# A change to a kernel

A Trainium2 kernel in raw Bass. Each change is traced through the code before it is run; then its result is given, and at the end why.

## The inputs

From the reference program:

~~~python
D_MODEL = 1024
BATCH = 1
SEQ = 256
DEPTH = 4
N_MIXERS = 3
N_MEM = 256
GRID_W = 64
HEAD_DIM = 64
ROPE_THETA = 10000.0
LN_EPS = 1e-5
RMS_EPS = 1e-6
MASK_VALUE = -1e30
FNET_GROUPS = 4
GQA_Q_HEADS = D_MODEL // HEAD_DIM
GQA_KV_HEADS = GQA_Q_HEADS // 4
Q_BLOCK = 128
DIL_PAIRS = ((128, 1), (512, 4), (2048, 16))
DIL_GROUPS = len(DIL_PAIRS)
DIL_HEADS = D_MODEL // HEAD_DIM
DIL_WIDTH = DIL_GROUPS * DIL_HEADS * HEAD_DIM
MEM_HEADS = 4
MEM_WIDTH = MEM_HEADS * HEAD_DIM
BRANCH_WIDTH = D_MODEL
INNER = BRANCH_WIDTH + MEM_WIDTH
TAIL = INNER + MEM_WIDTH
COLS_A = TAIL
COLS_B = GQA_Q_HEADS * HEAD_DIM + 2 * GQA_KV_HEADS * HEAD_DIM + TAIL
COLS_C = 3 * DIL_WIDTH + TAIL
N_LAYERS_A = (DEPTH + 2) // 3
N_LAYERS_B = (DEPTH + 1) // 3
N_LAYERS_C = DEPTH // 3
DEEPNORM_ALPHA = (2.0 * DEPTH) ** 0.25
DEEPNORM_BETA = (8.0 * DEPTH) ** -0.25
DEPTH_2 = 2
CHUNK = 128
D_MIX = D_MODEL
GMLP_HEADS = 4
GMLP_HEAD_DIM = 64
GMLP_W = GMLP_HEADS * GMLP_HEAD_DIM
SSD_HEADS = 6
def setup_inputs(seed=0):
    out = dict(first_inputs(seed))
    for name, value in second_inputs(seed + 1).items():
        if name != "x":
            out[name + "_2"] = value
    return out
def setup_inputs(seed=0):
    import zlib
    import numpy as np
    out = dict(_drawn_inputs(seed))
    spreads = {}
    factors = {'mem': 2.999,
     'w_mem_kv': 2.778,
     'q_norm_g': 8.0,
     'k_norm_g': 8.0,
     'gmlp_v_norm_g_2': 21.351,
     'gmlp_b_s_2': 8.0,
     'ssd_conv_b_2': 2.865,
     'ssd_norm_g_2': 4.023,
     'mla_q_norm_g_2': 8.0,
     'mla_kv_norm_g_2': 8.0,
     'final_norm_g_2': 22.465,
     'norm_mlp_g_2': 2.864}
    for name, (base, spread) in spreads.items():
        noise = np.random.default_rng([zlib.crc32(name.encode()), seed]).standard_normal(out[name].shape)
        drawn = base * np.exp(spread * noise) if base else spread * noise
        out[name] = __import__('jax').numpy.asarray(drawn.astype(out[name].dtype))
    for name, factor in factors.items():
        out[name] = (out[name] * factor).astype(out[name].dtype)
    return out
~~~

## The kernel

This version passes the check below. Parts that the changes do not touch are left out, as marked.

~~~python
from contextlib import ExitStack
import numpy as np
import concourse.bass as bass
from concourse import mybir
F32 = mybir.dt.float32
F32R = mybir.dt.float32r
I32 = mybir.dt.int32
ACT = mybir.ActivationFunctionType
ALU = mybir.AluOpType
AX = mybir.AxisListType
P = 128
S = 256
NB = S // P
D = 1024
# ... lines 15 to 47 left out
RAW_SLOTS = 3
SPLIT_SLOTS = 3
# ... lines 50 to 53 left out
CONST_AT = {}
def constants():
    t = token_order()
    parts = []
    def put(name, a):
# ... lines 59 to 61 left out
        CONST_AT[name] = (sum(x.shape[1] for x in parts), a.shape[1])
        parts.append(a)
    put("ident", np.eye(P))
# ... lines 65 to 80 left out
    put("axial_cos", np.concatenate([rc, cc], 1))
# ... lines 82 to 96 left out
    n_kept = sum(x.shape[1] for x in parts)
# ... lines 98 to 100 left out
    return np.ascontiguousarray(np.concatenate(parts, 1).astype(np.float32)), n_kept
def build(nc, A, out):
    _, n_kept = constants()
    with ExitStack() as ctx:
        def sb(name, shape, dt=F32):
            return ctx.enter_context(nc.sbuf_tensor(name, shape, dt))
        w_raw = sb("w_raw", [P, RAW_SLOTS, UNIT])
        w_hi = sb("w_hi", [P, SPLIT_SLOTS, UNIT], F32R)
        w_lo = sb("w_lo", [P, SPLIT_SLOTS, UNIT], F32R)
# ... lines 110 to 113 left out
        const = sb("const", [P, n_kept])
# ... lines 115 to 119 left out
        mkT = mem_kv[:, 0, :].rearrange("p (a m) -> p a m", a=2)
        mv = mem_kv[:, 1, :].rearrange("p (b n) -> p b n", b=NB)
        N_COL_A, N_COL_B = 80, 106
        col_a = sb("col_a", [P, N_COL_A])
# ... lines 124 to 132 left out
        bank = [ctx.enter_context(nc.psum_tensor(f"bank{i}", [P, 512], F32)) for i in range(8)]
        def K(name):
            at, n = CONST_AT[name]
            return const[:, at:at + n]
        ident = K("ident")
        class Steps:
            def __init__(self, name):
                self.sem = ctx.enter_context(nc.semaphore(name))
# ... lines 141 to 199 left out
        split_hi = Steps("split_hi")
        z_gated = Steps("z_gated")
        state_in = Steps("state_in")
        mixer_out = Steps("mixer_out")
        row_out = Steps("row_out")
        vector_step = Steps("vector_step")
# ... lines 206 to 211 stand in the diff
        rows_b_loaded = ctx.enter_context(nc.semaphore("rows_b_loaded"))
        ws_loaded = ctx.enter_context(nc.semaphore("ws_loaded"))
        gf_loaded = ctx.enter_context(nc.semaphore("gf_loaded"))
        stored = ctx.enter_context(nc.semaphore("stored"))
        units = []
        unit_done = {}
# ... lines 218 to 229 left out
        x_in = view(0, NB, D)
        mem_in = view(4096, NB, D)
        const_once = view(6144, 4 * HALF)
        rows_a = arena[0:N_COL_A, 7300:7300 + P]
# ... lines 234 to 264 left out
        tables_at = CONST_AT["dft_tok"][0]
        decay = const[:, tables_at:tables_at + NB * SSD_H * P].rearrange("p (i t) -> p i t", t=P)
# ... lines 267 to 270 left out
        assert CONST_AT["mla_cos"][0] >= tables_at + NB * SSD_H * P
# ... lines 272 to 284 left out
        def ln_cols(i):
            if i == 0:
                return col_a[:, 0:8], col_a[:, 8:16]
            return col_a[:, 16 + 8 * (i - 1):24 + 8 * (i - 1)], col_a[:, 48 + 8 * (i - 1):56 + 8 * (i - 1)]
# ... lines 289 to 302 left out
        block = ctx.enter_context(nc.Block())
# ... lines 304 to 309 left out
        C_EARLY_GATES = (4, 0, 1, "qm")
        C_PAIRS = [("d", 0, b) for b in range(NB)] + [("d", 1, b) for b in range(NB)] + [("d", 2, b) for b in range(NB)] + [("d", 3, b) for b in range(NB)]
# ... lines 312 to 352 left out
        def _(pe):
            def unit(source):
# ... lines 355 to 357 left out
                slot, (_, kts, n) = u % SPLIT_SLOTS, source
# ... lines 359 to 363 left out
            def hT(k, b=None):
                cols = slice(0, S) if b is None else slice(b * P, (b + 1) * P)
                return h_hi[:, k, cols], h_lo[:, k, cols]
            def rT(k, b=None):
                cols = slice(0, S) if b is None else slice(b * P, (b + 1) * P)
                return r_hi[:, k, cols], r_lo[:, k, cols]
# ... lines 370 to 381 left out
            def feature_major(key, b, source, act, reader=act_read, hidden=None, between=None):
# ... lines 383 to 387 left out
                _, kts, n = source
# ... lines 389 to 401 left out
            def token_major(keys, banks, sources, act, reader=act_read, hidden=None, opened=True, closed=True, between=None):
# ... lines 403 to 408 left out
                for s, source in enumerate(sources):
                    u, w = unit(source)
                    _, kts, n = source
# ... lines 412 to 428 left out
            def transposes(key, b, ins, reader, width=P):
# ... lines 430 to 433 left out
                for n, a in enumerate(ins):
                    i = nc.tensor.transpose(o[0:a.shape[1], n * width:n * width + P], a, ident)
                i.then_inc(product_done.sem, product_done.next(key))
            def hidden_from_rows(L, b0):
                for b in range(NB):
                    for j in range(4):
                        if b == 0:
                            pe.wait_ge(rows_normal.sem, rows_normal.at((L, 0, j // 2)))
                            if b0 + j in left:
                                pe.wait_ge(*left[b0 + j])
                            left[b0 + j] = tiles_read.after((L, "zt", j))
                        elif j < 2:
                            pe.wait_ge(rows_normal_v.sem, rows_normal_v.at(L))
                        else:
                            pe.wait_ge(rows_normal.sem, rows_normal.at((L, 1, 1)))
                        for m in range(2):
                            k = 2 * j + m
                            i = nc.tensor.transpose(bank[b0 + j][:, m * S + b * P:m * S + (b + 1) * P], z[:, b, k * P:(k + 1) * P], ident)
                        if b == NB - 1:
                            i.then_inc(product_done.sem, product_done.next((L, "zt", j)))
            def turn_rows(L, b, js=range(4)):
                for j in js:
# ... lines 456 to 462 left out
                    left[n_b] = (tiles_scaled if b == 0 and j != 1 else tiles_read).after((L, "zt", b, j))
                    for k in (2 * j, 2 * j + 1):
                        i = nc.tensor.transpose(bank[n_b][:, k % 2 * P:(k % 2 + 1) * P], z[:, b, k * P:(k + 1) * P], ident)
                    i.then_inc(product_done.sem, product_done.next((L, "zt", b, j)))
            def turn_last(L, b, js):
                for j in js:
# ... lines 469 to 472 left out
                    if b == 0:
                        if 4 + j in left:
                            pe.wait_ge(*left[4 + j])
                        left[4 + j] = (tiles_scaled if j % 2 else tiles_read).after((L, "zt", j))
                    for m in range(2):
                        k = 2 * j + m
                        i = nc.tensor.transpose(bank[4 + j][:, m * S + b * P:m * S + (b + 1) * P], z[:, b, k * P:(k + 1) * P], ident)
                    if b == 1:
                        i.then_inc(product_done.sem, product_done.next((L, "zt", j)))
            def turn_x(L, j):
                pe.wait_ge(*left[4 + j])
                left[4 + j] = act_read.after(("x", j))
                for b in range(NB):
                    for m in range(2):
                        i = nc.tensor.transpose(bank[4 + j][:, b * S + m * P:b * S + (m + 1) * P], tile_place(j)[:, m * S + b * P:m * S + (b + 1) * P], ident)
# ... lines 488 to 510 left out
            def stream_tiles(L, added, n):
                for j in (2 * n, 2 * n + 1):
                    if 4 + j in left:
                        pe.wait_ge(*left[4 + j])
                    left[4 + j] = tiles_read.after((L, "zt", j))
                    for b in range(NB):
                        pe.wait_ge(dve_read.sem, dve_read.at((*added, n, b)))
                        for m in range(2):
                            k = 2 * j + m
                            i = nc.tensor.transpose(bank[4 + j][:, m * S + b * P:m * S + (b + 1) * P], x[:, b, k * P:(k + 1) * P], ident)
                    i.then_inc(product_done.sem, product_done.next((L, "zt", j)))
# ... lines 522 to 534 left out
            def out_unit(L, i, n, k0, kts, bs=range(NB), turned=None):
                if bs[0] == 0:
                    open_unit[L, n, k0] = unit(rows_of(A["w_out"][i], k0 * P, kts, n * 512, 512))
                u, w = open_unit[L, n, k0]
                for b in bs:
                    for k in range(kts):
                        if n == 0 and b == 0 and k % 2 == 0:
                            pe.wait_ge(r_ready.sem, r_ready.at((L, (k0 + k) // 2)))
                        m = mm3(bank[2 * n + b][:, :], rT(k0 + k, b), [a[:, k, :] for a in w], False, k0 + k == 7)
                        if turned is not None and k == 1:
                            turned(L, 0, (0, 1))
                    if k0 == 4:
                        m.then_inc(product_done.sem, product_done.next((L, "wo", n, b)))
                    elif b == NB - 1:
# ... lines 549 to 554 stand in the diff
                           [mem_in[:, b, k * P:(k + 1) * P] for k in (2 * j, 2 * j + 1) for b in range(NB)], r_ready)
            pe.wait_ge(rows_a_loaded, 16 * ROW_A_DMAS)
# ... lines 557 to 566 stand in the diff
            left[5] = act_read.after(("mem", "v"))
            o = bank[5]
            for b in range(NB):
                for k in range(KT):
# ... lines 571 to 576 stand in the diff
                    pe.wait_ge(rows_b_loaded, 16 * ROW_B_DMAS)
                    if 2 in left:
                        pe.wait_ge(*left[2])
                    left[2] = act_read.after(("cols", "b"))
                    nc.tensor.transpose(bank[2][:, 0:N_COL_B], rows_b, ident[0:N_COL_B, 0:N_COL_B])\
                        .then_inc(product_done.sem, product_done.next(("cols", "b")))
                if kind == "a":
                    w = A["w_in_a"][j]
                    def spectrum():
                        if j == 0:
                            pe.wait_ge(consts_loaded, 32)
# ... lines 588 to 614 left out
                    def pair_scores(q):
                        if q == 0:
                            pe.wait_ge(act_read.sem, act_read.at((L, "qm")))
# ... lines 618 to 621 left out
                        for b in range(NB):
                            for par in range(2):
                                rows = slice(64 * par, 64 * par + 64)
                                i = nc.tensor.matmul(bank[4 + par][:, b * S:(b + 1) * S], qmT[rows, q, b * P:(b + 1) * P], mkT[rows, q, :], start=True, stop=True)
# ... lines 626 to 633 left out
                    def pair_values(q):
# ... lines 635 to 640 left out
                        for k in range(2):
                            for par in range(2):
                                i = nc.tensor.matmul(bank[B_OUT_BANK][64 * par:64 * par + 64, q * S:(q + 1) * S], mv[:, k, (2 * q + par) * DH:(2 * q + par + 1) * DH],
# ... lines 644 to 649 left out
                    feature_major((L, "qm"), A_QM_BANK[j], rows_of(w, 0, KT, INNER, MEM_W), hT, hidden=L if j == 0 else None)
# ... lines 651 to 677 left out
                elif kind == "b":
                    w = A["w_in_b"][0]
# ... lines 680 to 707 left out
                    def pair_scores(q):
                        kind, p = B_PAIRS[q]
                        if q == 0:
                            pe.wait_ge(act_read.sem, act_read.at((L, "qm")))
# ... lines 712 to 718 left out
                        for b in range(NB):
                            for par in range(2):
                                rows = slice(64 * par, 64 * par + 64)
                                qT_, kT_ = (b_qmT[rows, p, :], mkT[rows, p, :]) if kind == "m" else (bqT[rows, p, :], bkT[rows, p // 2, :])
# ... lines 723 to 799 left out
                else:
# ... lines 801 to 848 left out
                    def pair_scores(q):
                        kind, p, b = C_PAIRS[q]
                        if kind == "m":
                            if p == 0:
                                pe.wait_ge(gate_read.sem, gate_read.at((L, "qm")))
# ... lines 854 to 873 left out
                    def pair_turned(q):
                        for par in range(2):
                            pe.wait_ge(probs_scaled.sem, probs_scaled.at((L, q, par)))
                            pr = c_slot(q, par)
                            cols = [b * S + k * P for k in range(2) for b in range(NB)] if C_PAIRS[q][0] == "m" else [k * P for k in range(4)]
# ... lines 879 to 992 left out
            for l in range(2):
# ... lines 994 to 1161 left out
                def mix_out(n, kh, bs=range(NB)):
                    if bs[0] == 0:
                        open_unit[L, n, kh] = unit(rows_of(A["w_out_2"][l], kh * 512, 4, n * 512, 512))
# ... lines 1165 to 1239 left out
                def up(e):
                    for u in range(2):
                        feature_major((L, "up", e, u), (2 * e + u) % 4,
                                      rows_of(A["mlp_w1_2"][l], 0, KT, (2 * e + u) * 256, 256), hT,
                                      hidden=(L, "mlp") if e + u == 0 else None,
                                      between=(lambda: stream_tiles((L, "mlp"), (L, "wo"), 1)) if e + u == 0 else None)
                def down(e):
                    for u in range(2):
                        pe.wait_ge(r_ready.sem, r_ready.at((L, "up", e, u)))
                    for n in range(2):
                        token_major([(L, "dn", n, b) for b in range(NB)], [4 + 2 * n, 5 + 2 * n],
                                    [rows_of(A["mlp_w2_2"][l], e * 512, 4, n * 512, 512)],
# ... lines 1252 to 1260 left out
        def _(sp):
            def load_unit(u):
                source, kts, n = units[u]
                dst = w_raw[:, u % RAW_SLOTS, 0:kts * n].rearrange("p (k n) -> p k n", k=kts)
                if len(source.shape) == 3:
                    sp.dma_start(dst, source).then_inc(w_loaded[u % RAW_SLOTS], 16)
                else:
# ... lines 1268 to 1284 stand in the diff
                a = A[nm]
                flat = a.rearrange("l n -> (l n)") if len(a.shape) == 2 else a.rearrange("l k n -> (l k n)")
                n = flat.shape[0] // P
                sp.dma_start(rows_b[at:at + n, :], flat.rearrange("(k p) -> k p", p=P)).then_inc(rows_b_loaded, 16)
                at += n
            at = 0
            for nm in ("q_norm_g", "k_norm_g", "gmlp_v_norm_g_2", "ssd_dt_bias_2", "ssd_a_log_2", "ssd_d_2"):
                flat = A[nm].rearrange("l n -> (l n)")
                n = flat.shape[0]
                sp.dma_start(row[:, at:at + n], flat.partition_broadcast(P)).then_inc(rows_b_loaded, 16)
                at += n
# ... lines 1296 to 1301 stand in the diff
                        sp.dma_start(ws_raw, A["gmlp_w_s_2"][l].rearrange("h t s -> t h s")).then_inc(ws_loaded, 16)
            sp.wait_ge(product_done.sem, product_done.at(("d1", "co", 1)))
            sp.dma_start(gf, A["final_norm_g_2"].partition_broadcast(P)).then_inc(gf_loaded, 16)
            for b in range(NB):
                sp.wait_ge(row_out.sem, row_out.at(b))
                sp.dma_start(out[0, b * P:(b + 1) * P, :], z[:, b, :]).then_inc(stored, 16)
            sp.wait_ge(stored, 16 * NB)
        @block.gpsimd
        def _(pool):
            at = 0
            for a in (A["ln_in_g"], A["ln_in_b"], A["ln_g"], A["ln_b"]):
# ... lines 1313 to 1317 left out
        def _(act):
            def round_unit(u):
                _, kts, n = units[u]
                act.wait_ge(w_loaded[u % RAW_SLOTS], 16 * sum(len(units[n][0].shape) - 2 for n in range(u % RAW_SLOTS, u + 1, RAW_SLOTS)))
                if u >= SPLIT_SLOTS:
                    act.wait_ge(product_done.sem, product_done.at(unit_done[u - SPLIT_SLOTS]))
                nc.scalar.activation(w_hi[:, u % SPLIT_SLOTS, 0:kts * n], w_raw[:, u % RAW_SLOTS, 0:kts * n], ACT.Copy).then_inc(w_rounded.sem, w_rounded.next(u))
            def round_weights(key, ahead=SPLIT_SLOTS):
                for u in range(w_rounded.made, min(N_UNITS, product_done.unit[key] + 1 + ahead)):
                    round_unit(u)
            def evac(key, dst, src, func=ACT.Copy, scale=1.0, bias=0.0, ahead=SPLIT_SLOTS):
                round_weights(key, ahead)
                act.wait_ge(product_done.sem, product_done.at(key))
                args = {} if func == ACT.Copy else {"bias": bias}
                nc.scalar.activation(dst, src, func, scale=scale, **args).then_inc(act_read.sem, act_read.next(key))
            def flat2(a):
                return a.rearrange("p a b -> p (a b)")
            def hidden_hi(L, nxt, tiles, tiles_there):
                for j in range(4):
                    act.wait_ge(tiles_there.sem, tiles_there.at((L, "zt", j)))
                    nc.scalar.activation(flat2(h_hi[:, 2 * j:2 * j + 2, :]), tiles[:, j % 2, :], ACT.Copy)\
# ... lines 1339 to 1341 left out
            def half_hi(nxt, b, j, there):
                act.wait_ge(there.sem, there.made if there is tiles_scaled else there.at((L, "zt", b, j)))
# ... lines 1344 to 1348 left out
            def spectrum(L, j, g):
                round_weights((L, "f1", g, 0), 1)
# ... lines 1351 to 1354 left out
            def hidden_halves_hi(L, nxt, gain, shift):
                fourier = nxt[0] == "a"
                normal_rows(L, 0, 0)
                for j in (0, 2, 3):
# ... lines 1359 to 1361 left out
                    act.wait_ge(product_done.sem, product_done.at((L, "zt", 0, j)))
# ... lines 1363 to 1366 left out
                    ins.then_inc(tiles_scaled.sem, tiles_scaled.next((L, "zt", 0, j)))
                    half_hi(nxt, 0, j, tiles_scaled)
                    if j == 0:
                        half_hi(nxt, 0, 1, tiles_read)
                        round_weights((L, "zt", 1, 0), 1)
                if fourier:
                    normal_rows(L, 1, 0)
                    normal_rows(L, 1, 1)
                for j in range(4):
                    if fourier:
# ... lines 1377 to 1400 stand in the diff
                    evac(("cols", "b"), col_b[:], bank[2][:, 0:N_COL_B])
                if kind == "a":
                    def pair_exp(q):
                        round_weights((L, "s", q, 1), SPLIT_SLOTS - 1)
                        for par in range(2):
                            act.wait_ge(product_done.sem, product_done.at((L, "s", q, par)))
                            act.wait_ge(row_max.sem, row_max.at((L, q, par)))
# ... lines 1408 to 1412 left out
                    def pair_turned(q):
                        for par in range(2):
                            if q:
                                act.wait_ge(product_done.sem, product_done.at((L, "o", q - 1)))
                            evac((L, "t", q, par), probT[:, par, :], bank[B_TURN_BANK[par]][:, :], ahead=1)
                    def gate_silu(u):
                        round_weights((L, "gate", u), SPLIT_SLOTS - 1)
                        act.wait_ge(product_done.sem, product_done.at((L, "gate", u)))
                        nc.scalar.activation(flat2(gate[:, 2 * u:2 * u + 2, :]), bank[A_GATE_BANK[u]][:, :], ACT.Silu).then_inc(gate_read.sem, gate_read.next((L, "gate", u)))
                        round_weights((L, "gate", u))
                    evac((L, "qm"), flat2(qmT), bank[A_QM_BANK[j]][:, :], scale=0.125)
# ... lines 1424 to 1434 left out
                elif kind == "b":
                    def tokens(c):
                        for b in range(NB):
                            round_weights((L, "p", c, b), 1)
# ... lines 1439 to 1444 left out
                        round_weights((L, "p", c, 1))
                    def turn_q(t0):
                        for t in (t0, t0 + 1):
                            evac((L, "qt", t), flat2(bqT[:, 2 * t:2 * t + 2, :]), bank[B_TURN_BANK[t % 2]][:, :], scale=0.125, ahead=1)
                    def heads(q):
                        if 2 <= q < len(B_PAIRS) + 2:
                            for par in range(2):
                                round_weights((L, "t", q - 2, par), 0)
                                if q >= 3:
                                    act.wait_ge(product_done.sem, product_done.at(b_out_key(L, q - 3)))
                                evac((L, "t", q - 2, par), probT[:, par, :], bank[B_TURN_BANK[par]][:, :], ahead=0)
                        if q < len(B_PAIRS):
                            round_weights((L, "s", q, 1), SPLIT_SLOTS - 1)
# ... lines 1458 to 1468 left out
                    def gate_raw(u, b, func=ACT.Copy):
                        round_weights((L, "gate", u), 1)
                        act.wait_ge(product_done.sem, product_done.at((L, "gate", u)))
                        nc.scalar.activation(flat2(gate[:, 2 * u:2 * u + 2, :]), bank[b][:, :], func).then_inc(gate_read.sem, gate_read.next((L, "gate", u)))
                    def silu(u):
                        act.wait_ge(gate_read.sem, gate_read.at((L, "gate", u + 1)))
                        nc.scalar.activation(flat2(gate[:, 2 * u:2 * u + 4, :]), flat2(gate[:, 2 * u:2 * u + 4, :]), ACT.Silu).then_inc(gate_ready.sem, gate_ready.next((L, u)))
                    tokens(2)
                    tokens(0)
                    evac((L, "qm"), flat2(b_qmT), bank[1][:, :], scale=0.125, ahead=1)
                    heads(0)
                    for t in range(2):
                        evac((L, "kt", t), flat2(bkT[:, 2 * t:2 * t + 2, :]), bank[B_TURN_BANK[t]][:, :], ahead=1)
# ... lines 1482 to 1501 left out
                    round_weights((L, "t", 8, 1))
                    heads(11)
                else:
                    def pair_exp(q):
                        kind, _, _ = C_PAIRS[q]
                        round_weights((L, "s", q, 1), 0)
# ... lines 1508 to 1533 left out
                    def pair_turned(q):
                        round_weights((L, "t", q, 0), 0)
                        for par in range(2):
                            if q:
                                act.wait_ge(product_done.sem, product_done.at(c_out_key(L, q - 1)))
                            evac((L, "t", q, par), probT[:, par, :], bank[C_TURN_BANK[par]][:, :], ahead=0)
                    def turn(c, g):
                        for t in range(2):
                            evac((L, "xt", c, g, t), flat2((ckT if t else cqT)[:, g, 2 * (c % 2):2 * (c % 2) + 2, :]),
                                 bank[C_TURN_BANK[t]][:, :], scale=1.0 if t else 0.125, ahead=1)
                    def heads(*at, turned=None):
                        q = C_STEP.get(at)
                        if q is not None:
                            if q >= 1:
                                pair_turned(q - 1)
                            round_weights((L, "s", q, 1))
                            pair_exp(q)
                        if turned is not None:
                            if q is None:
                                round_weights((L, "xt", *turned, 0), SPLIT_SLOTS - 1)
                            turn(*turned)
                            round_weights((L, "xt", *turned, 1))
                        if q is not None:
                            pair_scaled(q)
                    def gate_raw(u, b):
                        round_weights((L, "gate", u), 1)
                        act.wait_ge(product_done.sem, product_done.at((L, "gate", u)))
                        nc.scalar.activation(flat2(gate[:, 2 * u:2 * u + 2, :]), bank[b][:, :], ACT.Copy)\
# ... lines 1562 to 1580 left out
                    for n, u in enumerate(C_EARLY_GATES):
                        heads("gates", n, turned=(1, 2) if n == 1 else None)
                        if u == "qm":
                            round_weights((L, "qm"), 1)
                            act.wait_ge(product_done.sem, product_done.at((L, "qm")))
                            nc.scalar.activation(flat2(c_qmT), bank[C_BANK["gates", n, 0]][:, :], ACT.Copy, scale=0.125).then_inc(gate_read.sem, gate_read.next((L, "qm")))
# ... lines 1587 to 1590 left out
                    nc.scalar.activation(flat2(gate[:, 8:10, :]), flat2(gate[:, 8:10, :]), ACT.Silu).then_inc(gate_ready.sem, gate_ready.next((L, "early")))
# ... lines 1592 to 1596 left out
                    nc.scalar.activation(flat2(gate[:, 4:6, :]), bank[2][:, :], ACT.Silu).then_inc(gate_read.sem, gate_read.next((L, "gate", 2)))
# ... lines 1598 to 1607 left out
                    nc.scalar.activation(flat2(gate[:, 6:8, :]), flat2(gate[:, 6:8, :]), ACT.Silu).then_inc(gate_ready.sem, gate_ready.next((L, "late")))
# ... lines 1609 to 1611 left out
                else:
# ... lines 1613 to 1616 left out
                    def tile_scaled(j):
                        act.wait_ge(product_done.sem, product_done.at((L, "zt", j)))
# ... lines 1619 to 1622 left out
                        ins.then_inc(tiles_scaled.sem, tiles_scaled.next((L, "zt", j)))
                    def tile_hi(j):
                        there = tiles_scaled if j % 2 else tiles_read
                        act.wait_ge(there.sem, there.at((L, "zt", j)))
# ... lines 1627 to 1640 left out
            def half_squares(L, key, b, n):
                cols = slice(n * 512, (n + 1) * 512)
                row_squares(z[:, b, cols], x[:, b, cols], S_(2 * b + n, 1), (L, key, b, n))
            for l in range(2):
# ... lines 1645 to 1665 left out
                def head_tiles(p):
                    evac((L, "qt", p), flat2(mqT[0:M_QK, 2 * p:2 * p + 2, :]), bank[QT_BANK[p]][0:M_QK, :], scale=float(M_QK) ** -0.5)
                    evac((L, "kt", p), flat2(mkvT[0:M_QK, 2 * p:2 * p + 2, :]), bank[KT_BANK[p]][0:M_QK, :])
# ... lines 1669 to 1680 left out
                def pair_turned(p):
                    for h in (2 * p, 2 * p + 1):
                        if p:
                            act.wait_ge(product_done.sem, product_done.at((L, "o", 0) if p == 1 else (L, "co", 0)))
                        evac((L, "t", h), probT[:, h % 2, 0:384], bank[MLA_TURN_BANK[h % 2]][:, 0:384], ahead=0)
# ... lines 1686 to 1705 left out
                evac((L, "rms"), masked[:, 0, 0:S], bank[RMS_BANK][:, 0:S])
                latents_hi(0)
                latents_hi(1)
                round_weights((L, "xbc", 1))
                latents_hi(2)
                for n in range(2):
                    for b in range(NB):
                        evac((L, "qb", n, b), qtok[:, b, n * 288:(n + 1) * 288], bank[QB_BANK[2 * n + b]][:, 0:288], ahead=2 + n * b)
                for n in range(2):
                    for b in range(NB):
                        key, o = (L, "kv", n, b), bank[KV_BANK[2 * n + b]][:, 0:384].rearrange("p (h d) -> p h d", h=3)
                        round_weights(key, 2 + n * b)
# ... lines 1718 to 1726 left out
                evac((L, "xs", 1), xs[:, 1, :], bank[XS_BANK[1]][:, 0:SSD_W], ahead=2)
# ... lines 1728 to 1735 left out
                evac((L, "st"), st_sb, bank[ST_BANK][:, 0:192])
                act.wait_ge(z_gated.sem, z_gated.at(L))
                for g in range(4):
                    row_squares(split_t[:, 1, 0:192], flat2(y_b)[:, 192 * g:192 * g + 192], S_(496 + g, 1), (L, "y", g))
# ... lines 1740 to 1755 left out
                nc.scalar.activation(flat2(r_hi[:, 0:2, :]), bank[GATING_BANK][:, :], ACT.Copy).then_inc(split_hi.sem, split_hi.next((L, "at")))
# ... lines 1757 to 1760 left out
                round_weights((L, "t", 3))
                act.wait_ge(product_done.sem, product_done.at((L, "co", 0)))
                nc.scalar.activation(flat2(r_hi[:, 5:7, :]), bank[HEAD_BANK[0]][:, :], ACT.Copy).then_inc(split_hi.sem, split_hi.next((L, "co", 0)))
# ... lines 1764 to 1766 left out
                round_weights((L, "co", 1))
                round_weights((L, "wo", 1, 0), SPLIT_SLOTS - 1)
                hidden_hi((L, "mlp"), (L, "mlp"), split_t, tiles_read)
                round_weights((L, "wo", 1, 1))
                for e in range(8):
# ... lines 1772 to 1775 left out
                    for u in range(2):
                        t = (2 * e + u) % 4
                        round_weights((L, "up", e, u))
# ... lines 1779 to 1787 left out
                        nc.scalar.activation(flat2(r_hi[:, t0:t0 + 2, :]), relu, ACT.Square).then_inc(square_hi.sem, square_hi.next((L, "up", e, u)))
            round_weights(("d1", "dn", 1, 1))
# ... lines 1790 to 1794 left out
        def _(dve):
            v = nc.vector
            def weights(key, ahead=SPLIT_SLOTS - 1):
                for u in range(w_split.made, min(N_UNITS, product_done.unit[key] + 1 + ahead)):
                    _, kts, n = units[u]
                    s, m = u % SPLIT_SLOTS, kts * n
                    dve.wait_ge(w_rounded.sem, w_rounded.at(u))
                    v.tensor_tensor(w_lo[:, s, 0:m], w_raw[:, u % RAW_SLOTS, 0:m], w_hi[:, s, 0:m].bitcast(F32), ALU.subtract)\
                        .then_inc(w_split.sem, w_split.next(u))
            def product(key, ahead=SPLIT_SLOTS - 1):
                weights(key, ahead)
                dve.wait_ge(product_done.sem, product_done.at(key))
# ... lines 1807 to 1821 left out
                    stt(t, a, -0.5, t, MUL, MUL)
                    stt(y, t, 1.5, y, ADD, MUL)
            def flat2(a):
                return a.rearrange("p a b -> p (a b)")
            def split(hi, lo, value):
                link(v.tensor_copy(hi, value))
                return v.tensor_tensor(lo, value, hi.bitcast(F32), SUB)
            def split_hidden(L, nxt, b0, gain, shift, js=range(4)):
                for j in range(js[0], js[-1] + 2):
                    if j in js:
                        product((L, "zt", j))
                        if j >= 2:
                            dve.wait_ge(h_ready.sem, h_ready.at((nxt, j - 2)))
                        for m in range(2):
                            k = 2 * j + m
                            src, dst = bank[b0 + j][:, m * S:(m + 1) * S], split_t[:, j % 2, m * S:(m + 1) * S]
                            if shift is None:
                                ins = v.tensor_scalar(dst, src, gain[:, k:k + 1], None, MUL)
                            else:
                                ins = v.tensor_scalar(dst, src, gain[:, k:k + 1], shift[:, k:k + 1], MUL, ADD)
                        ins.then_inc(tiles_read.sem, tiles_read.next((L, "zt", j)))
                    if j - 1 in js:
                        pair = slice(2 * j - 2, 2 * j)
                        dve.wait_ge(tiles_read.sem, tiles_read.at((L, "zt", j - 1)))
                        dve.wait_ge(h_rounded.sem, h_rounded.at((nxt, j - 1)))
                        v.tensor_tensor(flat2(h_lo[:, pair, :]), split_t[:, (j - 1) % 2, :], flat2(h_hi[:, pair, :]).bitcast(F32), SUB)\
# ... lines 1848 to 1851 left out
            def hidden_halves(L, nxt, gain, shift):
                def half_lo(b, j):
                    pair, cols = slice(2 * j, 2 * j + 2), slice(b * P, (b + 1) * P)
                    dve.wait_ge(h_rounded.sem, h_rounded.at((nxt, b, j)))
                    v.tensor_tensor(h_lo[:, pair, cols], tile_slot(j), h_hi[:, pair, cols].bitcast(F32), SUB).then_inc(h_ready.sem, h_ready.next((nxt, b, j)))
                def scaled(b, j):
                    product((L, "zt", b, j), 1)
# ... lines 1859 to 1861 left out
                    ins.then_inc(tiles_read.sem, tiles_read.next((L, "zt", b, j)))
                out_stats(L, 0, 0, SPLIT_SLOTS - 1)
# ... lines 1864 to 1875 left out
                weights((L, "zt", 1, 0), 1)
# ... lines 1877 to 1879 left out
                for j in range(5):
# ... lines 1881 to 1883 left out
                    if j:
                        dve.wait_ge(tiles_read.sem, tiles_read.at((L, "zt", 1, j - 1)))
# ... lines 1886 to 1900 left out
            def out_stats(L, n, b, ahead):
                product((L, "wo", n, b), ahead)
# ... lines 1903 to 1905 left out
            def gated(L, j, key, src, parts=range(3), ahead=SPLIT_SLOTS - 1):
                t, pair = split_t[:, 0, :], slice(2 * j, 2 * j + 2)
                for part in parts:
                    if part == 0:
                        product(key, ahead)
                        v.scalar_tensor_tensor(t, src, 1.0 / ALPHA, flat2(gate[:, pair, :]), MUL, MUL).then_inc(out_read.sem, out_read.next(key))
                    elif part == 1:
                        dve.wait_ge(out_read.sem, out_read.at(key))
                        v.tensor_copy(flat2(r_hi[:, pair, :]), t).then_inc(gated_hi.sem, gated_hi.next((L, j)))
                    else:
                        dve.wait_ge(gated_hi.sem, gated_hi.at((L, j)))
                        v.tensor_tensor(flat2(r_lo[:, pair, :]), t, flat2(r_hi[:, pair, :]).bitcast(F32), SUB).then_inc(r_ready.sem, r_ready.next((L, j)))
                        dve.wait_ge(r_ready.sem, r_ready.made)
            def normalise(i, parts):
                n = len(parts)
                link(v.reciprocal(S_(52 + 2 * (i % PROBS), n), S_(32 + 4 * (i % PROBS), n)))
                return S_(52 + 2 * (i % PROBS), n)
            for j in range(4):
                dve.wait_ge(split_hi.sem, split_hi.at(("mem", j)))
# ... lines 1925 to 1937 stand in the diff
            dve.wait_ge(consts_loaded, 32)
            dve.wait_ge(tables_rounded.sem, tables_rounded.at(0))
            v.tensor_tensor(flat2(dft_lo[:, :, :]), const_once, flat2(dft_hi[:, :, :]).bitcast(F32), SUB).then_inc(tables_split.sem, tables_split.next("lo"))
            for li, (kind, j) in enumerate(LAYERS):
                L = f"{kind}{j}"
                if kind == "a":
                    for g in range(4):
                        product((L, "f1", g, 1), SPLIT_SLOTS - 1 - j)
# ... lines 1946 to 1948 left out
                    if j == 1:
                        weights((L, "qm"), 1)
                    for q in range(2):
                        for par in range(2):
                            product((L, "s", q, par), 1)
# ... lines 1954 to 1962 left out
                            ins.then_inc(probs_normal.sem, probs_normal.next((L, q, par)))
                    weights((L, "gate", 0))
                    for of in (4, 0, 1, 2, 3):
                        key, n_b = ((L, "mo"), B_OUT_BANK) if of == 4 else ((L, "f2", of), A_SPECTRUM_BANK[of])
                        weights(key)
                        dve.wait_ge(gate_read.sem, gate_read.at((L, "gate", of)))
# ... lines 1969 to 1974 stand in the diff
                        gb = g.unsqueeze(1).to_broadcast([P, NB, DH])
                        tt(gcos[:, n, :, :], cos_t, gb, MUL)
                        g4 = g.rearrange("p (h r e) -> p h r e", h=2, r=2)
                        for b in range(NB):
                            s4 = sin_t[:, b, :].rearrange("p (h r e) -> p h r e", h=2, r=2)
                            o4 = gsin[:, n, b, :].rearrange("p (h r e) -> p h r e", h=2, r=2)
                            for r in range(2):
                                tt(o4[:, :, r, :], s4[:, :, r, :], g4[:, :, 1 - r, :], MUL)
                    def norms(at, n, key, src, before=None):
                        for b in range(NB):
                            weights((L, *key, b), 1)
# ... lines 1986 to 1988 left out
                        if before is not None:
                            weights((L, before), 1)
# ... lines 1991 to 2015 left out
                    def pair_max(q):
                        for par in range(2):
                            product((L, "s", q, par), 1)
# ... lines 2019 to 2029 left out
                    def heads_out(q):
# ... lines 2031 to 2034 left out
                        gated(L, q // 2 - 1 if q > 1 else 4, b_out_key(L, q), bank[B_OUT_BANK][:, :], ahead=0)
                    norms(0, 4, ("p", 2), k_sq[:, :, 0, :])
                    for b in range(NB):
                        weights((L, "p", 0, 0), b)
                        rope_k(b)
                    norms(8, 8, ("p", 0), b_sq, "qm")
                    rope_q(0, 0)
                    pair_max(0)
                    weights((L, "s", 0, 1))
# ... lines 2044 to 2046 left out
                    weights((L, "s", 1, 1))
                    pair_normal(1)
                    norms(24, 8, ("p", 1), b_sq)
                    weights((L, "gate", 4), 1)
                    rope_q(1, 0)
                    pair_max(2)
                    weights((L, "s", 2, 1))
                    rope_q(1, 1)
                    for q in range(3, len(B_PAIRS)):
                        pair_normal(q - 1)
                        pair_max(q)
                        weights((L, "s", q, 1))
# ... lines 2059 to 2062 left out
                    weights((L, "t", 8, 1), SPLIT_SLOTS)
                    heads_out(len(B_PAIRS) - 1)
                else:
# ... lines 2066 to 2068 left out
                    def rope(c, g, bs=range(NB)):
                        for b in bs:
                            product((L, "p", c, g, b))
                            if c + g:
                                product((L, "xt", *((c, g - 1) if g else (c - 1, 2)), 1))
# ... lines 2074 to 2094 left out
                    def pair_max(q):
                        kind, _, b = C_PAIRS[q]
                        for par in range(2):
                            sl = 2 * (q % 2) + par
                            product((L, "s", q, par), 1)
# ... lines 2100 to 2102 left out
                            else:
                                if q >= 2:
                                    product((L, "t", q - 2, par), 0)
# ... lines 2106 to 2116 left out
                    def heads_out(j, key):
                        weights(key, 0 if j == 3 else SPLIT_SLOTS - 1)
                        if j == 2:
                            dve.wait_ge(gate_read.sem, gate_read.at((L, "gate", 2)))
                        else:
                            dve.wait_ge(gate_ready.sem, gate_ready.at((L, "late" if j == 3 else "early")))
                        gated(L, j, key, bank[C_OUT_BANK][:, :], ahead=0 if j == 3 else SPLIT_SLOTS - 1)
                    def heads(*at):
                        if at in C_STEP:
# ... lines 2126 to 2128 left out
                            weights((L, "s", q, 1), SPLIT_SLOTS)
# ... lines 2130 to 2163 left out
                else:
# ... lines 2165 to 2174 left out
                    dve.wait_ge(act_read.sem, act_read.at(("cols", "b")))
                    gain, shift = ln_cols(li + 1)
                    for j in (0, 2):
# ... lines 2178 to 2182 left out
                        ins.then_inc(tiles_read.sem, tiles_read.next((L, "zt", j)))
# ... lines 2184 to 2203 left out
            for l in range(2):
# ... lines 2205 to 2343 left out
                def state_rows():
# ... lines 2345 to 2357 left out
                    v.tensor_tensor(yf, yf, flat2(zg), MUL).then_inc(z_gated.sem, z_gated.next(L))
# ... lines 2359 to 2472 left out
                def tile_scaled(j):
# ... lines 2474 to 2479 left out
                    ins.then_inc(tiles_read.sem, tiles_read.next(((L, "mlp"), "zt", j)))
                def tile_lo(j):
                    pair = slice(2 * j, 2 * j + 2)
                    dve.wait_ge(tiles_read.sem, tiles_read.at(((L, "mlp"), "zt", j)))
# ... lines 2484 to 2499 left out
                for e in range(8):
# ... lines 2501 to 2504 left out
                    for u in range(2):
# ... lines 2506 to 2510 left out
                        v.tensor_tensor(flat2(r_lo[:, t0:t0 + 2, :]), f, flat2(r_hi[:, t0:t0 + 2, :]).bitcast(F32), SUB).then_inc(r_ready.sem, r_ready.next((L, "up", e, u)))
# ... lines 2512 to 2538 left out
~~~

## The check

Each version is built for the chip and then run in the instruction-level simulator with its race detector on. The run must end, and the outputs must be finite and agree with the reference within bounds. A version can fail by a data race, a semaphore race, a deadlock, NaN or inf, wrong values, a read of memory that it has not written, or a refusal by the build. The simulator fills memory that was never written with NaN and refuses most reads of bytes that still belong to an earlier tile.

## Change 1, to the kernel above

~~~diff
--- before.py
+++ after.py
@@ -206,6 +206,7 @@
         w_loaded = [ctx.enter_context(nc.semaphore(f"w_loaded{i}")) for i in range(RAW_SLOTS)]
         ident_loaded = ctx.enter_context(nc.semaphore("ident_loaded"))
         consts_loaded = ctx.enter_context(nc.semaphore("consts_loaded"))
+        tables_loaded = ctx.enter_context(nc.semaphore("tables_loaded"))
         x_loaded = ctx.enter_context(nc.semaphore("x_loaded"))
         mem_loaded = ctx.enter_context(nc.semaphore("mem_loaded"))
         rows_a_loaded = ctx.enter_context(nc.semaphore("rows_a_loaded"))
@@ -549,6 +550,8 @@
                         m.then_inc(product_done.sem, product_done.next(("unit", u)))
                 unit_done[u] = (L, "wo", n, NB - 1) if k0 == 4 else ("unit", u)
             pe.wait_ge(ident_loaded, 16)
+            for _ in range(14):
+                nc.tensor.matmul(bank[3][:, 0:P], ident, ident, start=True, stop=True)
             pe.wait_ge(mem_loaded, 16)
             for j in range(4):
                 transposes(("mem", "t", j), 4 + j,
@@ -557,10 +560,11 @@
             left[0] = act_read.after(("cols", "a"))
             nc.tensor.transpose(bank[0][:, 0:N_COL_A], rows_a, ident[0:N_COL_A, 0:N_COL_A])\
                 .then_inc(product_done.sem, product_done.next(("cols", "a")))
+            for _ in range(6):
+                nc.tensor.matmul(bank[3][:, :], ident, mem_in[:, 0, 0:512], start=True, stop=True)
             for j in range(4):
                 pe.wait_ge(r_ready.sem, r_ready.at(("mem", "t", j)))
             feature_major(("mem", "k"), 4, rows_of(A["w_mem_kv"], 0, KT, 0, MEM_W), rT)
-            hidden_from_rows("in", 0)
             u, w = unit(rows_of(A["w_mem_kv"], 0, KT, MEM_W, MEM_W))
             if 5 in left:
                 pe.wait_ge(*left[5])
@@ -571,6 +575,7 @@
                     i = mm3(o[:, b * MEM_W:(b + 1) * MEM_W], rT(k, b), [a[:, k, :] for a in w], k == 0, k == KT - 1)
             i.then_inc(product_done.sem, product_done.next(("mem", "v")))
             unit_done[u] = ("mem", "v")
+            hidden_from_rows("in", 0)
             for li, (kind, j) in enumerate(LAYERS):
                 L = f"{kind}{j}"
                 if li == 1:
@@ -1268,17 +1273,17 @@
                     for part in range(2):
                         sp.dma_start(dst[:, :, part * n // 2:(part + 1) * n // 2], source[:, :, part, :]).then_inc(w_loaded[u % RAW_SLOTS], 16)
             sp.dma_start(const[:, 0:P], A["const"][:, 0:P]).then_inc(ident_loaded, 16)
+            sp.dma_start(mem_in, A["mem"][0].rearrange("(b p) d -> p b d", p=P)).then_inc(mem_loaded, 16)
             load_unit(0)
-            sp.dma_start(mem_in, A["mem"][0].rearrange("(b p) d -> p b d", p=P)).then_inc(mem_loaded, 16)
             xv = A["x"][0].rearrange("(c b a) d -> a b c d", a=4, b=4)
             for a in range(4):
-                for b in range(4):
-                    p0 = (a % 2) * 64 + b * 16
-                    sp.dma_start(x_in[p0:p0 + 16, a // 2, :], xv[a, b]).then_inc(x_loaded, 16)
+                p0 = (a % 2) * 64
+                sp.dma_start(x_in[p0:p0 + 64, a // 2, :], xv[a]).then_inc(x_loaded, 16)
             load_unit(1)
             load_unit(2)
             sp.dma_start(const_once, A["const"][:, n_kept:]).then_inc(consts_loaded, 16)
-            sp.dma_start(const[:, P:], A["const"][:, P:n_kept]).then_inc(consts_loaded, 16)
+            late = CONST_AT["axial_cos"][0]
+            sp.dma_start(const[:, P:late], A["const"][:, P:late]).then_inc(consts_loaded, 16)
             at = 0
             for nm in ("norm_mix_g_2", "norm_mlp_g_2", "ssd_conv_w_2", "ssd_conv_b_2", "mla_q_norm_g_2", "mla_kv_norm_g_2",
                        "ssd_norm_g_2", "gmlp_b_s_2"):
@@ -1296,6 +1301,8 @@
             for u in range(RAW_SLOTS, N_UNITS):
                 sp.wait_ge(w_split.sem, w_split.at(u - RAW_SLOTS))
                 load_unit(u)
+                if u == 2 * RAW_SLOTS:
+                    sp.dma_start(const[:, late:], A["const"][:, late:n_kept]).then_inc(tables_loaded, 16)
                 for l, key in enumerate((("c0", "wo", 1, 1), ("d0", "wst"))):
                     if u == product_done.unit[key] + RAW_SLOTS + 1:
                         sp.wait_ge(product_done.sem, product_done.at(key))
@@ -1377,24 +1384,27 @@
                         for g in ((0, 1), (2,), (3,), ())[j]:
                             spectrum(nxt, 1, g)
                     half_hi(nxt, 1, j, tiles_read)
-            round_unit(0)
             for j in range(4):
                 act.wait_ge(product_done.sem, product_done.at(("mem", "t", j)))
                 nc.scalar.activation(flat2(r_hi[:, 2 * j:2 * j + 2, :]), bank[4 + j][:, :], ACT.Copy).then_inc(split_hi.sem, split_hi.next(("mem", j)))
+            round_unit(0)
+            evac(("cols", "a"), col_a[:], bank[0][:, 0:N_COL_A], ahead=0)
             round_unit(1)
-            evac(("cols", "a"), col_a[:], bank[0][:, 0:N_COL_A])
-            act.wait_ge(x_loaded, 256)
+            act.wait_ge(x_loaded, 64)
             for b, n in BY_SCALAR:
+                if b == 1:
+                    round_unit(2)
                 act.wait_ge(row_stats.sem, row_stats.at(("in", b)))
                 nc.scalar.activation(z[:, b, n * 512:(n + 1) * 512], x_in[:, b, n * 512:(n + 1) * 512], ACT.Identity,
                                      scale=S_(8 + b, 1), bias=S_(10 + b, 1)).then_inc(rows_normal.sem, rows_normal.next(("in", b, n)))
+            evac(("mem", "k"), flat2(mkT[:, :, :]), bank[4][:, :], ahead=0)
+            evac(("mem", "v"), flat2(mv[:, :, :]), bank[5][:, :], ahead=0)
             hidden_hi("in", "a0", split_t, tiles_read)
             act.wait_ge(ident_loaded, 16)
             act.wait_ge(consts_loaded, 32)
             nc.scalar.activation(flat2(dft_hi[:, :, :]), const_once, ACT.Copy)
             nc.scalar.activation(ident_r[:], ident, ACT.Copy).then_inc(tables_rounded.sem, tables_rounded.next(0))
-            evac(("mem", "k"), flat2(mkT[:, :, :]), bank[4][:, :])
-            evac(("mem", "v"), flat2(mv[:, :, :]), bank[5][:, :])
+            round_weights(("a0", "qm"), 1)
             for li, (kind, j) in enumerate(LAYERS):
                 L = f"{kind}{j}"
                 if li == 1:
@@ -1925,13 +1935,15 @@
                 v.tensor_tensor(flat2(r_lo[:, 2 * j:2 * j + 2, :]), bank[4 + j][:, :], flat2(r_hi[:, 2 * j:2 * j + 2, :]).bitcast(F32), SUB)\
                     .then_inc(r_ready.sem, r_ready.next(("mem", "t", j)))
             weights(("mem", "k"), 0)
-            dve.wait_ge(x_loaded, 256)
+            dve.wait_ge(x_loaded, 64)
             for b in range(NB):
                 for n in range(2):
                     link(v.bn_stats(S_(128 + 12 * b + 6 * n, 6), x_in[:, b, n * 512:(n + 1) * 512]))
+                if b == 1:
+                    weights(("mem", "v"), 0)
                 row_norm("in", b)
             normal_half("in", x_in[:, 1, 0:512])
-            weights(("mem", "v"), 0)
+            weights(("a0", "qm"), 0)
             dve.wait_ge(act_read.sem, act_read.at(("cols", "a")))
             split_hidden("in", "a0", 0, *ln_cols(0))
             weights(("a0", "qm"))
@@ -1969,6 +1981,7 @@
                         gated(L, of, key, bank[n_b][:, :], ahead=1)
                 elif kind == "b":
                     dve.wait_ge(rows_b_loaded, 16 * ROW_B_DMAS)
+                    dve.wait_ge(tables_loaded, 16)
                     for n, g in enumerate((q_gain, k_gain)):
                         cos_t = K("axial_cos").rearrange("p (b d) -> p b d", b=NB)
                         sin_t = K("axial_sin").rearrange("p (b d) -> p b d", b=NB)
~~~

### Trace

1. The diff, in order.
 - New semaphore `tables_loaded`.
 - PE: 14 warm-up matmuls of `ident` into `bank[3][:, 0:P]`, and 6 more reading `mem_in[:, 0, 0:512]` into all of bank 3.
 - PE: `hidden_from_rows("in", 0)` moves from between the `("mem","k")` and `("mem","v")` products to after the latter.
 - SP: `mem_in` is loaded before unit 0. `x_in` comes in 4 DMAs of 64 partitions instead of 16 of 16. `const` is cut at `axial_cos`, and its tail is loaded at unit 6.
 - ACT: the prologue is reordered, with `ahead=0` on three `evac` calls, `round_unit(2)` in the `BY_SCALAR` loop, and `round_weights(("a0","qm"), 1)` at the end.
 - DVE: `x_loaded` is awaited at 64, `weights(("mem","v"), 0)` moves earlier, and `weights(("a0","qm"), 0)` is new.
 - DVE, kind b: a wait for `tables_loaded` at 16.

2. Warm-up matmuls. `pe.wait_ge(ident_loaded, 16)` precedes the first 14, and `pe.wait_ge(mem_loaded, 16)` precedes the 6. The operands are F32 in SBUF, and the outputs are 128 and 512 fp32 columns, so at most one 2 KiB bank. Does any other engine touch bank 3 meanwhile? The mem transposes use banks 4 to 7, `cols a` bank 0, and the mem products banks 4 and 5. The next user of bank 3 is `hidden_from_rows` at j = 3, also on PE; the Trainium skill states that matmuls start and complete in program order. The readers wait for `product_done` of `("in","zt",3)`, which follows. This closes.

3. Could `mem_in` be overwritten under the 6 matmuls? The next increment on PE is that of `("mem","k")`, which completes after them. The later writers of that arena range are left out.

4. Loads. x: four increments of 16 make 64, and both waits say 64. Row ranges: a = 0 gives partitions 0:64 of block 0, a = 1 gives 64:128, and a = 2, 3 the same in block 1. The old offset `b * 16` with 16 rows of c becomes the order (b, c) of `xv[a]`, so the values match. The destination is [64, 1024] and the source [4, 16, 1024], equal in element count; whether the builder takes the differing ranks is not shown. `consts_loaded` still receives two increments, 32.

5. Table tail. `const[:, late:]` is written at u = 6, after `w_split.at(3)`. Kind b waits for 16 before `K("axial_cos")`. Kinds c and d on DVE come later in the same stream. Uses of the tail by other engines are left out.

6. Units. PE opens unit 0 for `mem k`, unit 1 for `mem v`, and unit 2 for `("a0","qm")` as the first unit printed there. What does `product_done.unit[key]` hold? Its definition is left out, but its uses fix it: `round_weights` goes to `unit[key] + 1 + ahead`, and with `ahead=0` `weights(("mem","k"), 0)` must split unit 0 alone, so it is the index of the last opened unit. For keys without a unit of their own, the old `evac(("cols","a"))` with ahead 3 reaches -1 + 1 + 3 = 3, that is, units 0 to 2.

7. ACT, new order. Four `split_hi` copies; `round_unit(0)`; `evac` of `cols a` with ahead 0, bound 0, rounding nothing; `round_unit(1)`. The `BY_SCALAR` list is left out, but `hidden_from_rows` waits for `rows_normal` at (0,0), (0,1), (1,1) and for `rows_normal_v` for the other half, so b == 1 occurs once and `round_unit(2)` runs once. Then `evac` of `mem k` has bound 0 + 1 + 0 = 1, and `mem v` bound 2: nothing new. At this point `w_rounded.made` is 3: units 0, 1, 2. Next is `hidden_hi("in", "a0", split_t, tiles_read)`, whose first instruction is `act.wait_ge(tiles_there.sem, tiles_there.at((L, "zt", j)))` with j = 0. Unit 3 is rounded only after that wait, at the earliest inside `hidden_hi` in its left-out lines, and otherwise in `round_weights(("a0","qm"), 1)`, whose bound is 2 + 1 + 1 = 4.

8. DVE before `split_hidden`. Unit 0 is split by `weights(("mem","k"), 0)`. Unit 1 is split at b == 1, where it waits for `w_rounded` of 1, which ACT gives before any `row_stats` wait: no cycle. `row_norm("in", 1)` follows, and ACT's (1,1) half waits for it after `round_unit(2)`. `weights(("a0","qm"), 0)` has bound 3 and splits unit 2, rounded already. `w_split.made` is now 3. `cols a` has been evacuated. This part closes.

9. DVE, `split_hidden` with j = 0. Its first call is `product((L, "zt", j))`, with default `ahead=SPLIT_SLOTS - 1`, that is 2; `product` calls `weights(key, ahead)` before it waits for the product. What is `unit[("in","zt",0)]`? In the old order `hidden_from_rows` came when only unit 0 was open: bound 0 + 1 + 2 = 3, so units up to 2, which the old `evac` of `cols a` had rounded. That matches exactly. In the new order `unit(rows_of(A["w_mem_kv"], 0, KT, MEM_W, MEM_W))` precedes it, so the index is 1 and the bound 1 + 1 + 2 = 4. The loop is `range(3, 4)`: u = 3 is taken, with `dve.wait_ge(w_rounded.sem, w_rounded.at(3))`.

10. Who rounds unit 3 before that? By step 7 nobody: ACT stands at `tiles_read` of `("in","zt",0)`. That increment is `ins.then_inc(tiles_read.sem, ...)` in `split_hidden`, after the `product` call in which DVE is held. So DVE waits for ACT's fourth rounding, and ACT waits for DVE's first tile. The left-out lines of `hidden_hi` lie after the blocked wait in its first trip and cannot help. PE does not break it either: both waits are between ACT and DVE only. Loading of unit 3 is free, since SP needs only `w_split.at(0)`.

11. Does the wait for the later `weights(("a0","qm"))` matter? Its bound is 5, but it follows the blocked place.

12. Weighing. The warm-up accesses, the x counts and the first unit splits close. The moved `hidden_from_rows` raises the unit index of the `("in","zt",j)` keys by one, while ACT's rounding before `hidden_hi` stops at unit 2. The cycle of steps 9 and 10 does not depend on timing and is met in the prologue. Among what remains open are the hidden definition of `unit`, and whether the builder takes the x DMA shape. The forecast is a hang.

Verdict before the run: it deadlocks (chance of passing: 10 in 100).

### Result

The version deadlocked.

~~~text
DeadlockException: Deadlock detected!
simulate(): machine quiescent with 49 timeline(s) still parked — deadlock:
  core 0 I-11237: parked on SemWait { wait: SyncWait { sync_type: semaphore, id: 108, ant_name: Some("w_rounded"), wait_mode: sem_ge_imm, wait_value: Some(4), wait_reg: None }, receive_overhead_ns: 7 }
  core 0 I-14247: parked on SemWait { wait: SyncWait { sync_type: semaphore, id: 96, ant_name: Some("barrier_Pool_Activation_PE_DVE_SP_gather"), wait_mode: sem_ge_imm, wait_value: Some(4), wait_reg: None }, receive_overhead_ns: 8 }
  core 0 I-224: parked on SemWait { wait: SyncWait { sync_type: semaphore, id: 119, ant_name: Some("h_ready"), wait_mode: sem_ge_imm, wait_value: Some(1), wait_reg: None }, receive_overhead_ns: 29 }
[cut]
~~~

## Trying a fix

Steps 9 and 10 found this fault. I-11237's `w_rounded` at 4 is DVE's wait for unit 3 inside `split_hidden`; I-224's `h_ready` at 1 fits PE awaiting `a0`'s first hidden tile. The message is cut before ACT's line. A repair must restore bound 3; doing so in `split_hidden` keeps ACT's new order.

~~~diff
--- before.py
+++ after.py
@@ -1840,5 +1840,5 @@
                 for j in range(js[0], js[-1] + 2):
                     if j in js:
-                        product((L, "zt", j))
+                        product((L, "zt", j), SPLIT_SLOTS - 2 if L == "in" else SPLIT_SLOTS - 1)
                         if j >= 2:
                             dve.wait_ge(h_ready.sem, h_ready.at((nxt, j - 2)))
~~~

For the `in` tiles the bound becomes 1 + 1 + 1 = 3, already split, so DVE gives `tiles_read` and ACT proceeds. The following `weights(("a0","qm"))` wants units 3 and 4: ACT rounds 3 in `round_weights(("a0","qm"), 1)` and 4 at the start of `evac((L, "qm"))`, before it waits for that product. Other calls keep ahead 2. The remaining risk is a left-out reader of the late constant columns or of `mem_in`'s arena range; a pass is likelier than not. Chance of passing: 77 in 100.

The patched version passed the check.

The run confirms that the reordered prologue completes in the simulator once DVE no longer asks for unit 3 before the first tile; the patched version was not run on a chip. The patch cures the fault: it removes the wait that closed the cycle and adds no order. It gives up no hunk of the change, only DVE's call for a fourth unit during the `in` tiles. No hunk was tested alone. The words before the patch that a repair must restore bound 3 were too strict: by the printed code, rounding unit 3 on ACT before `hidden_hi` would open the cycle too, but that was not run.

## Why change 1 failed

A look-ahead bound counts from the last unit opened before its key. It may therefore name no unit that the other engine prepares only behind a wait for something that the asking engine gives only after its request.

In the passing kernel index 0 protected the line: units 0 to 2 were rounded before `hidden_hi`.

The rule comes from the code. The waits are plain semaphore waits, and the Trainium skill's page "Debugging Trainium Hangs" names unsatisfiable semaphore waits as a cause of hangs, so a chip would hang too (not run).

The trace in hindsight. The forecast was right, and by the real cause. Steps 9 and 10 decided it and hold. The definition of `unit[key]` and the rest of `hidden_hi` are left out; step 6 inferred the first from its uses, and both the message and the pass of the patched version support it. That pass settles for the simulator the doubts over the rank of the x DMA, the warm-up matmuls in bank 3 and the split constant load, since the patched version keeps them all. No second fault showed.

To carry over. When a block of products moves past the opening of a weight unit, recompute each look-ahead bound keyed to that block, and check that the engine preparing those units reaches them before it waits for anything that the demanding engine gives only after that demand.
